# A change to a kernel

A Trainium2 kernel in Tile. Each change is traced through the code before it is run; then its result is given, and at the end why.

## The inputs

From the reference program:

~~~python
D_MODEL = 1024
BATCH = 1
SEQ = 1024
DEPTH = 2
CTX_LEN = 256
GRID_W = 64
MIX_WIDTH = D_MODEL
A_WIDTH = MIX_WIDTH // 2
A_GROUPS = 4
A_GROUP_CH = A_WIDTH // A_GROUPS
A_CHUNK = 128
NA_HEADS = 8
NA_HEAD_DIM = (MIX_WIDTH - A_WIDTH) // NA_HEADS
NA_WIDTH = NA_HEADS * NA_HEAD_DIM
NA_WIN_ROWS = 8
NA_WIN_COLS = 16
O_NA_Q = 2 * A_WIDTH
O_NA_K = O_NA_Q + NA_WIDTH
O_NA_V = O_NA_K + NA_WIDTH
AB_IN_WIDTH = O_NA_V + NA_WIDTH
FN_WIDTH = MIX_WIDTH // 2
FN_GROUPS = 4
FN_GROUP_CH = FN_WIDTH // FN_GROUPS
GLA_HEADS = 4
GLA_VAL_WIDTH = MIX_WIDTH - FN_WIDTH
GLA_KEY_WIDTH = GLA_VAL_WIDTH // 2
GLA_DK = GLA_KEY_WIDTH // GLA_HEADS
GLA_DV = GLA_VAL_WIDTH // GLA_HEADS
GLA_LOW_RANK = 16
GLA_GATE_TEMP = 16.0
GLA_CHUNK = 64
O_Q = FN_WIDTH
O_K = O_Q + GLA_KEY_WIDTH
O_V = O_K + GLA_KEY_WIDTH
O_G = O_V + GLA_VAL_WIDTH
O_A = O_G + GLA_VAL_WIDTH
CD_IN_WIDTH = O_A + 2 * GLA_LOW_RANK
FFN_HIDDEN = -(-8 * D_MODEL // (3 * 256)) * 256
ROPE_BASE = 10000.0
RMS_EPS = 1e-6
~~~

The reference program's inputs, by name, type and shape:

~~~text
x: float32 [1, 1024, 1024]
c: float32 [1, 1024]
ctx: float32 [1, 256, 1024]
c_ctx: float32 [1024]
ada_w: float32 [2, 1024, 6144]
ada_b: float32 [2, 6144]
norm_mix_w: float32 [2, 1024]
norm_ffn_w: float32 [2, 1024]
ffn_w_gate: float32 [2, 1024, 2816]
ffn_w_up: float32 [2, 1024, 2816]
ffn_w_down: float32 [2, 2816, 1024]
ab_w_in: float32 [1, 1024, 2560]
ab_w_out: float32 [1, 1024, 1024]
ab_sgu_norm_w: float32 [1, 512]
ab_sgu_w: float32 [1, 4, 128, 128]
ab_sgu_b: float32 [1, 4, 128]
ab_rel_bias: float32 [1, 8, 15, 31]
cd_w_in: float32 [1, 1024, 2080]
cd_w_out: float32 [1, 1024, 1024]
cd_decay_w_fwd: float32 [1, 16, 256]
cd_decay_b_fwd: float32 [1, 256]
cd_decay_w_bwd: float32 [1, 16, 256]
cd_decay_b_bwd: float32 [1, 256]
cd_head_norm_w: float32 [1, 128]
final_norm_w: float32 [1024]
~~~

## The kernel

This version passes the check below. Parts that the changes do not touch are left out, as marked.

~~~python
from contextlib import ExitStack
from itertools import chain
import numpy as np
import concourse.bass as bass
import concourse.tile as tile
from concourse import mybir
from concourse.masks import make_identity
from concourse._compat import with_exitstack
F32 = mybir.dt.float32
F32R = mybir.dt.float32r
I32 = mybir.dt.int32
AF = mybir.ActivationFunctionType
# ... lines 13 to 16 left out
P = 128
D = 1024
KT = D // P
T = 1024
CT = 256
TA = T + CT
# ... lines 23 to 28 left out
XBLK = [(0, 512), (512, 512)]
BLK = XBLK + [(T, CT)]
# ... lines 31 to 35 left out
def mm3(nc, out, w, x, start, stop):
    (wh, wl), (xh, xl) = w, x
    nc.tensor.matmul(out, wh, xh, start=start, stop=False)
    nc.tensor.matmul(out, wh, xl, start=False, stop=False)
    nc.tensor.matmul(out, wl, xh, start=False, stop=stop)
# ... lines 41 to 43 left out
def wslab(s, src, nk, nc_, into=None):
    w = s.wp
    raw = w.tile([P, nk, nc_], F32, name="wraw", tag="wraw", bufs=s.nraw)
    s.nc.sync.dma_start(raw, src.rearrange("(k p) n -> p k n", p=P))
    hi, lo = into or [w.tile([P, nk, nc_], F32R, name=f"w{x}", tag=f"w{x}", bufs=s.nw) for x in ("hi", "lo")]
    split(s, hi, lo, raw)
    return hi, lo
def psum(s, tag, name=None):
    if tag == "s" and s.single:
        return s.pp.tile([P, 512], F32, name=name or tag, tag="q", bufs=4)
    if tag != "s":
        return s.ps.tile([P, 512], F32, name=name or tag, tag=tag, bufs=2 if tag == "t" else 1)
    if s.half is None:
        pair = psum2(s, name)
        s.half = pair[:, 512:]
        return pair[:, :512]
    half, s.half = s.half, None
    return half
# ... lines 62 to 64 left out
def tick(s, n=1):
    for _ in range(n):
        if s.bg is not None and next(s.bg, 0) == 0:
            s.bg = None
def drain(s):
    while s.bg is not None:
        tick(s)
def gemm_t(s, w, h, out, blk):
    o, n = blk
    ws, outs = (w, out) if isinstance(w, list) else ([w], [out])
    for k in range(KT):
        for w, out in zip(ws, outs):
            mm3(s.nc, out, (w[0][:, k, :], w[1][:, k, :]),
# ... lines 78 to 93 left out
    pt = psum(s, "t", "setup")
# ... lines 95 to 106 left out
    pt = psum(s, "t", "setup")
# ... lines 108 to 120 left out
def ada(s, a, l, vecs, eng):
    nc = s.nc
    for i, m in enumerate(vecs):
# ... lines 124 to 156 left out
        else:
            for v in range(2):
                for q in range(2):
                    pt = psum(s, "mo"[q], "adat")
# ... lines 161 to 169 left out
def ada_half(s, a, l, vecs):
    nc = s.nc
    for m in vecs:
        sums = s.adap.tile([P, 2, 8], F32, name="adasum", tag="adasum", bufs=1)
        for hf in range(2):
# ... lines 175 to 187 left out
            for v in range(2):
                pt = psum(s, "mo"[v], "adat")
# ... lines 190 to 213 left out
        pt = psum(s, "s", "xt")
# ... lines 215 to 234 left out
def rstd(s, xT, blk, add=None):
# ... lines 236 to 250 left out
def norm(s, xT, hT, l, which, blk, r=None, share=False):
# ... lines 252 to 278 left out
class Sums:
# ... lines 280 to 286 left out
    def operand(self, hT, i, k):
# ... lines 288 to 291 left out
        k0, o = {1: (0, 0), 2: (4, 0), 4: (4, 512), 5: (0, 512)}[i]
        return [hT[k0 + k][x][:, o:o + 512] for x in range(2)]
# ... lines 294 to 297 left out
        self.s, self.xT, self.l, self.blk, self.acc = s, xT, l, blk, None
# ... lines 299 to 367 left out
    ws = [[], []]
# ... lines 369 to 470 left out
def quad(s, feed, xs, u, out, done, ctx=None):
# ... lines 472 to 474 left out
    def beside(w, x, half):
        for k in range(4):
            mm3(nc, pc[x], (w[0][:, k, :], w[1][:, k, :]), ctx[0](4 * half + k), k == half == 0, k == 3 and half == 1)
        if half:
            ctx[1](x, pc[x])
    def product(i):
        w = feed.take()
        ps = psum(s, "s", "qp")
        for k in range(4):
            mm3(nc, ps, (w[0][:, k, :], w[1][:, k, :]), xs(i, k), k == 0, k == 3)
        if ctx and i in (1, 2, 3):
            beside(w, *{1: (0, 0), 2: (0, 1), 3: (1, 1)}[i])
        if i in (1, 2, 5, 7):
            tick(s)
# ... lines 489 to 515 left out
class Hidden:
# ... lines 517 to 519 left out
    def tile(self, tag, bufs=1, dt=F32, n=512):
        pool = self.s.fh if tag == "hu" else self.s.fp
        return pool.tile([P, n], dt, name=tag, tag=tag, bufs=bufs)
    def gated_ctx(self, x, ps):
        self.g[2, x] = self.tile(f"gc{x}", n=CT)
# ... lines 525 to 542 left out
    def plain(self, ws, hT, y):
        nc = self.s.nc
        o, n = BLK[y]
        for mats in ((0, 1),) if y == 1 else ((0,), (1,)):
            ps = {m: [psum(self.s, "t" if y == 1 and m == 0 else "s", "pg")[:, :n] for _ in range(2)] for m in mats}
            for k in KORDER if y == 1 else range(KT):
                for m in mats:
                    for x in range(2):
                        hi, lo = ws[m][x][k // 4]
                        c = slice(k % 4 * P, k % 4 * P + P)
                        mm3(nc, ps[m][x], (hi[:, c], lo[:, c]), [h[:, o:o + n] for h in hT[k]], k == 0, k == KT - 1)
            for x in range(2):
                if 0 in mats:
                    tag = "ua" if (y, x) == (1, 0) else f"gc{x}" if y == 2 else f"g{y}{x}"
# ... lines 557 to 573 left out
def last_rows(s, w, j):
    ws = {}
    for i, c in enumerate((0, 4)):
# ... lines 577 to 580 left out
        ws[c] = [[u[:, x, :].rearrange("p (k n) -> p k n", k=4) for u in (hi, lo)] for x in range(2)]
    return ws
def down_sums(s, feed, xT, hs, l, blocks, behind=None, last=False, ws=None):
    order = [(c, y, o, n) for c in (0, 4) for y, (o, n) in enumerate(blocks)]
    if last:
        order = [(c, y, o, n) for y, (o, n) in enumerate(blocks) for c in (0, 4)]
    if behind:
        order = [(c, o // 512, o, n) for o, n in TAIL for c in (0, 4)]
    ws = ws or {}
    for i, (c, y, o, n) in enumerate(order):
# ... lines 591 to 593 left out
        for k in range(4):
            ps = psum(s, "ttmo"[k], "dn")
            for x in range(2):
                hi, lo = hs[y, x]
                mm3(s.nc, ps[:, :n], [u[:, k, :] for u in ws[c][x]], (hi[:, o2], lo[:, o2]), x == 0, x == 1)
            residual(s, xT, c + k, (o, n), ps[:, :n], l, 5)
        if c == 0:
            tick(s)
        if not behind and not last and i % len(blocks) == len(blocks) - 1:
# ... lines 603 to 605 left out
def out_proj(s, w, mix, xT, l, blocks, order, norms, behind):
    q0, nq = min(order), len(order)
    kept = {}
    todo = list(zip(blocks, ((0, 2, 4, 6), (2, 4, 6, 0), (4, 6, 0, 2))))
    steps = [(blk, k0) for blk, ks in todo for k0 in ks]
    ahead, after = {0: (0, 2, 4)}, {0: (6,), 4: (0,), 8: (2,)}
    weights = lambda k: wslab(s, w[q0 * P:(q0 + nq) * P, k * P:(k + 2) * P], nq, 2 * P)
    for i, (blk, k0) in enumerate(steps):
# ... lines 614 to 616 left out
        wh, wl = kept[k0]
        ps = [psum(s, "s", "op") for _ in range(2)]
        for part in (order[:-1], order[-1:]):
            for x in range(2):
                c = slice(x * P, (x + 1) * P)
                for q in part:
                    mm3(s.nc, ps[x][:, :n], (wh[:, q - q0, c], wl[:, q - q0, c]),
                        (mix[q][0][:, o:o + n], mix[q][1][:, o:o + n]), q == order[0], q == order[-1])
        with s.tc.high_priority(offset=400 if blk != blocks[0] else 0):
# ... lines 626 to 628 left out
            for x in range(2):
                residual(s, xT, k0 + x, blk, ps[x][:, :n], l, 2)
        for x in range(2):
            norms[blk].add(k0 + x)
        if k0 == todo[i // 4][1][-1]:
            behind(blk)
def v_slab(s, w, c0, n, extra=False):
    into = [slot(s, x, (P, KT // 2, n), F32R, name="wx") for x in range(2)] if extra else None
    lo = wslab(s, w[0:D // 2, c0:c0 + n], KT // 2, n)
    hi = wslab(s, w[D // 2:D, c0:c0 + n], KT // 2, n, into)
    return [(p[0][:, k, :], p[1][:, k, :]) for p in (lo, hi) for k in range(KT // 2)]
def gemm_v(s, h, t, w, out):
    for k in range(KT):
        sl = slice(t * P, (t + 1) * P)
        mm3(s.nc, out, (h[k][0][:, sl], h[k][1][:, sl]), w[k], k == 0, k == KT - 1)
def gmlp(s, a, hT, mixd, job, beside):
    nc = s.nc
    w = a["ab_w_in"][0]
    with ExitStack() as es:
        gp = es.enter_context(s.tc.tile_pool(name="gp", bufs=1, side="right"))
        sw = gp.tile([P, 4, P], F32, name="sw", tag="ug", bufs=2)
        nc.sync.dma_start(sw, a["ab_sgu_w"][0].rearrange("g p q -> p g q"))
        pt = psum(s, "t", "swt")
# ... lines 652 to 665 left out
        for i in range(2):
            if i == 1:
                qw = proj_w(s, a, [job])
            for t in range(nt):
# ... lines 670 to 674 left out
                tick(s, t % 2)
# ... lines 676 to 680 left out
        for i in range(2):
            for t0, tn in groups:
# ... lines 683 to 690 left out
                for g in range(2 * i, 2 * i + 2):
                    ps = psum(s, "t", "gt")
                    c = slice((g % 2) * P, (g % 2 + 1) * P)
                    mm3(nc, ps[:, :tn * P], (swh[:, g, :], swl[:, g, :]), (hi[:, :tn, c], lo[:, :tn, c]), True, True)
                    nc.scalar.activation(vs[i][t0 // 4][:, :tn, c], ps[:, :tn * P].rearrange("p (t c) -> p t c", c=P),
                                         AF.Identity, bias=s.col["sgb"][:, g:g + 1])
        for j, _ in enumerate(beside):
            tick(s, j % 4 == 0)
        for i in range(2):
            if i == 0:
                uw.append(v_slab(s, w, 256, 256))
            for t0, tn in groups:
                pts = [psum(s, "t", "ut") for _ in range(2)]
                for t in range(tn):
                    ps = psum(s, "s", "gu")
                    gemm_v(s, hT, t0 + t, uw[i], ps[:, :256])
                    u = gp.tile([P, 256], F32, name="ug", tag="ug", bufs=2)
                    nc.scalar.activation(u, ps[:, :256], AF.Gelu_apprx_tanh)
                    nc.vector.tensor_tensor(u, u, vt(i, t0 + t), ALU.mult)
                    for g, pt in enumerate(pts):
                        nc.tensor.transpose(pt[:, t * P:(t + 1) * P], u[:, g * P:(g + 1) * P], s.ident)
                    tick(s, t % 4 < 3)
                for g, pt in enumerate(pts):
                    store_split(s, mixd[2 * i + g], (t0 * P, tn * P), pt[:, :tn * P])
def store_split(s, dst, blk, src, scale=None):
    o, n = blk
    hi = s.st.tile([P, 512], F32R, name="sthi", tag="sthi", bufs=s.nst)
    lo = s.st.tile([P, 512], F32R, name="stlo", tag="stlo", bufs=s.nst)
    if scale is None:
        split(s, hi[:, :n], lo[:, :n], src)
    else:
        s.nc.scalar.mul(hi[:, :n], src, scale)
        s.nc.vector.scalar_tensor_tensor(lo[:, :n], src, scale, f32(hi[:, :n]), ALU.mult, ALU.subtract)
    s.nc.sync.dma_start(dst[0][:, o:o + n], f32(hi[:, :n]))
    s.nc.sync.dma_start(dst[1][:, o:o + n], f32(lo[:, :n]))
def dpair(s, name, shape):
    return [s.dp.tile(shape, F32, name=f"{name}_{x}") for x in "hl"]
def proj_w(s, a, jobs):
    return [wslab(s, a["ab_w_in"][0][:, c0:c0 + P], KT, P) for c0, _, _ in jobs]
def proj_t(s, a, hT, jobs, bank="s", pre=None, ws=None):
    ws = ws or proj_w(s, a, jobs)
    for b, blk in enumerate(BLK):
        if pre:
            for nxt in BLK[b + (b > 0):b + 2]:
                pre(nxt)
        for i in range(0, len(ws), 3 if bank == "s" else 1):
            j = slice(i, i + (3 if bank == "s" else 1))
            ps = [psum(s, bank, "qk") for _ in ws[j]]
            gemm_t(s, ws[j], hT, [x[:, :blk[1]] for x in ps], blk)
            for x, (_, dst, scale) in zip(ps, jobs[j]):
                store_split(s, dst, blk, x[:, :blk[1]], scale)
def values_b(s, a, hT, vd, i, bank="s"):
    nc = s.nc
    ws = v_slab(s, a["ab_w_in"][0], 2048 + 256 * i, 256)
    yield 1
    for t in range(TA // P):
        ps = psum(s, bank, "av")
        sl = slice(t * P, (t + 1) * P)
        for k in range(KT):
            mm3(nc, ps[:, :256], (hT[k][0][:, sl], hT[k][1][:, sl]), ws[k], k == 0, k == KT - 1)
            if k == 3:
                yield 1
        vt = s.st.tile([P, 4, 2, 64], F32R, name="vt", tag="sthi", bufs=s.nst)
        p4 = ps[:, :256].rearrange("p (h d) -> p h d", h=4)
        nc.scalar.copy(vt[:, :, 0, :], p4)
        nc.vector.tensor_tensor(vt[:, :, 1, :], p4, f32(vt[:, :, 0, :]), ALU.subtract)
        nc.sync.dma_start(vd[i][t], f32(vt.rearrange("p h x d -> p h (x d)")))
        yield 1
def proj_steps(s, a, hT, jobs):
    for job in jobs:
        _, dst, scale = job
        w, = proj_w(s, a, [job])
        for blk in BLK:
            o, n = blk
            ps = psum(s, "m", "qk")
            for k in range(KT):
                mm3(s.nc, ps[:, :n], (w[0][:, k, :], w[1][:, k, :]),
                    (hT[k][0][:, o:o + n], hT[k][1][:, o:o + n]), k == 0, k == KT - 1)
                if k < KT - 1 and k % (2 if n == 512 else 4) == (1 if n == 512 else 3):
# ... lines 770 to 785 stand in the diff
            sel = 0 if o < T else 1
            s.nc.vector.scalar_tensor_tensor(x[:, :n], ps[:, :n], s.mod[l][:, 16 + k, sel:sel + 1], x[:, :n],
                                             ALU.mult, ALU.add)
            s.nc.sync.dma_start(xd[k][:, o:o + n], x[:, :n])
            yield 1
def bias_rows(s, a, pool, rbd):
    rb = pool.tile([120, P], F32, name="rb")
    s.nc.gpsimd.memset(rb, 0.0)
    s.nc.sync.dma_start(rb[:, 48:79], a["ab_rel_bias"][0].rearrange("h i j -> (h i) j"))
    for h in range(NH):
        r = slice(15 * h, 15 * h + 15)
        s.nc.sync.dma_start(rbd[r], rb[r].rearrange("r (o c) -> r o c", o=1).to_broadcast([15, 64, P]))
        yield 1
def natten(s, a, hT, qd, kd, vd, rbd, beside, dst, done):
    nc = s.nc
    nt = TA // P
    with ExitStack() as es:
        ap = es.enter_context(s.tc.tile_pool(name="ap", bufs=1, side="right"))
        cmask = ap.tile([P, 64], F32, name="cmask")
        nc.sync.dma_start(cmask, a["k_cmask"])
        def load(h):
            p, r = h // 2, 64 * (h % 2)
            kk = slot(s, h % 2, dt=F32R, name="kk")
            for x in range(2):
                nc.sync.dma_start(f32(kk[64 * x:64 * x + 64, :]), kd[p][x][r:r + 64, :])
            vv = slot(s, 2 + h % 2, (P, nt, P), F32R, name="vv")
            nc.sync.dma_start(f32(vv), vd[h // 4][:, :, h % 4, :].rearrange("t p e -> p t e"))
            eb = ap.tile([P, 14, 64], F32, name="eb", tag="eb", bufs=2)
            for q in range(2):
                off = rbd[:].offset + (h * 15 + 1 - q) * 64 * P + 63
                nc.sync.dma_start(eb[64 * q:64 * q + 64], bass.AP(tensor=rbd[:].tensor, offset=off,
                                                                 ap=[[P - 1, 64], [64 * P, 14], [1, 64]]))
            return p, r, kk, vv, eb
        def masked(head):
            eb = head[-1]
            nc.vector.tensor_tensor(eb, eb, cmask.rearrange("p (o k) -> p o k", o=1)
                                    .to_broadcast([P, 14, 64]), ALU.add)
            ib = ap.tile([P, 9, 64], F32, name="ib", tag="ib", bufs=1)
            nc.gpsimd.tensor_scalar(ib, eb[:, 2:11, :], 1.0, 1.0, ALU.mult, ALU.mult)
            nc.gpsimd.memset(ib[64:128, 0, :], NEG)
            nc.gpsimd.memset(ib[0:64, 8, :], NEG)
            return *head, ib
        def scores(qq, kk, x0, xn, bias):
            sp = psum2(s, "sp")
            parts = [(0, T, CT)]
            if xn:
                parts += [(256, x0, 256), (512, x0 + 256, xn - 256)]
            for o, t0, n in parts:
                for x in range(2):
                    nc.tensor.matmul(sp[:, o:o + n], qq[:, x, :], kk[:, t0:t0 + n], start=x == 0, stop=x == 1)
            y = ap.tile([P, 832], F32, name="y", tag="y", bufs=3)
            st = ap.tile([P, 8], F32, name="sst", tag="sst", bufs=4)
            nc.vector.tensor_reduce(st[:, 0:1], sp[:, :256], AX.X, ALU.max)
            if xn:
                nc.vector.tensor_tensor_reduce(y[:, 256:256 + xn], sp[:, 256:256 + xn], bias, 1.0, -3e38,
                                               ALU.add, ALU.max, st[:, 1:2])
                nc.vector.tensor_scalar(st[:, 2:3], st[:, 0:1], st[:, 1:2], -1.0, ALU.max, ALU.mult)
                nc.scalar.activation(y[:, 256:256 + xn], y[:, 256:256 + xn], AF.Exp, bias=st[:, 2:3],
                                     accum_out=st[:, 4:5])
            else:
                nc.vector.tensor_scalar(st[:, 2:3], st[:, 0:1], -1.0, None, ALU.mult)
            nc.scalar.activation(y[:, :256], sp[:, :256], AF.Exp, bias=st[:, 2:3], accum_out=st[:, 3:4])
            if xn:
                nc.vector.tensor_tensor(st[:, 3:4], st[:, 3:4], st[:, 4:5], ALU.add)
            nc.vector.reciprocal(st[:, 5:6], st[:, 3:4])
            nc.gpsimd.tensor_scalar(y[:, :256 + xn], y[:, :256 + xn], st[:, 5:6], 1.0, ALU.mult, ALU.mult)
            return y
        def queries(b0, head):
            p, r, _, _, eb, ib = head
            qq = ap.tile([P, 2, 256], F32R, name="qq", tag="qq", bufs=QA+1)
            for x in range(2):
                for y in range(2):
                    nc.sync.dma_start(f32(qq[64 * y:64 * y + 64, x, :]),
                                      qd[p][(x + y) % 2][r:r + 64, b0 * P:(b0 + 2) * P])
            info = []
            for i in (b0, b0 + 1):
                if b0 >= T // P:
                    info.append((0, 0, None))
                else:
# ... lines 865 to 875 left out
        def turn(y, b, x0, xn, place):
# ... lines 877 to 882 left out
            for c0 in range(0, len(tiles), 4):
                grp = tiles[c0:c0 + 4]
                pt = psum(s, "t", "pt")
                for jj, (c, n, sl) in enumerate(grp):
# ... lines 887 to 898 left out
        def values(b0, head, o_ps, place):
# ... lines 900 to 909 left out
            for q, (sl, kt, ba, bz, n) in enumerate(ops):
# ... lines 911 to 923 left out
        heads = [masked(load(0))]
        pairs = [(h, b0) for h in range(NH) for b0 in range(0, nt, 2)]
        tiles = []
        def front(j):
# ... lines 928 to 930 left out
            return scores(qq[:, :, b * P:(b + 1) * P], heads[h][2], *info[b])
        o_ps = place = None
        def ask(m):
            if m < len(pairs):
                tiles.append(queries(pairs[m][1], heads[pairs[m][0]]))
# ... lines 936 to 938 left out
        tick(s, 7)
        for j in range(2 * len(pairs) + 1):
# ... lines 941 to 945 left out
            if j % 2 == 0:
                if place:
# ... lines 948 to 951 left out
                    values(pb0, heads[ph], o_ps[:, 256 * n:256 * (n + 1)], place)
# ... lines 953 to 961 left out
            if h + 1 < NH and j % 2:
                if b0 == LD0:
                    heads.append(load(h + 1))
                if b0 == 4:
                    heads[-1] = masked(heads[-1])
def cd_values(s, a, hT, vd, pre):
# ... lines 968 to 971 left out
    with ExitStack() as es:
        cv = es.enter_context(s.tc.tile_pool(name="cv", bufs=1, side="right"))
        ws = []
# ... lines 975 to 988 left out
        for t0 in range(0, nt, 4):
            ts = range(t0, min(t0 + 4, nt))
            pre(BLK[t0 // 4])
            for i in range(2):
                pss = [psum(s, "s", "va") for _ in ts]
                for k in range(KT):
                    for t, ps in zip(ts, pss):
                        sl = slice(t * P, (t + 1) * P)
                        mm3(nc, ps[:, :272], (hT[k][0][:, sl], hT[k][1][:, sl]), ws[KT * i + k],
# ... lines 998 to 1005 left out
def cd_in(s, a, hT, gl):
# ... lines 1007 to 1010 left out
    with ExitStack() as es:
        qp = es.enter_context(s.tc.tile_pool(name="qp", bufs=1, side="right"))
        def project(name, pt):
            c0 = (768 if name == "k" else 512) + P * pt
            wt = wslab(s, w[:, c0:c0 + P], KT, P)
            for o, n in BLK if name == "k" else XBLK:
# ... lines 1017 to 1058 left out
        for d, pt in pairs:
# ... lines 1060 to 1069 left out
        for d, pt in pairs:
# ... lines 1071 to 1085 left out
        ahead = [wslab(s, w[:, g * P:(g + 1) * P], KT, P) for g in range(2)]
# ... lines 1087 to 1092 left out
def gla_states(s, a, hT, gl, vd, fd, ahead):
# ... lines 1094 to 1098 left out
    with ExitStack() as es:
        gp = es.enter_context(s.tc.tile_pool(name="gs", bufs=1, side="right"))
# ... lines 1101 to 1108 left out
        def products(pt, t0, kts):
# ... lines 1110 to 1112 left out
            for d in range(2):
                kt, j0 = kts[d]
                st = sts[d][pt]
                ps = psum(s, "mo"[d], "kv")
                for j in range(2):
                    o = ps[:, :256] if t0 == NC else ps[:, 256 * j:256 * (j + 1)]
                    mm3(nc, o, (kt[0][:, j0 + j, :], kt[1][:, j0 + j, :]), (v[0][:, j, :], v[1][:, j, :]),
# ... lines 1120 to 1130 left out
        def states(pt):
# ... lines 1132 to 1151 left out
            for o, n in XBLK:
# ... lines 1153 to 1168 left out
                for j in range(0, 4, 2):
                    products(pt, o // P + j, [(kt, j) for kt in kts])
            for n in range(NC - 1):
                for d in range(2):
                    ct, nx = (n, n + 1) if d == 0 else (NC - 1 - n, NC - 2 - n)
                    st = sts[d][pt]
                    stt(st[:, nx, :], st[:, ct, :], sms[d][pt][:, 1, ct:ct + 1], st[:, nx, :], ALU.mult, ALU.add)
        states(0)
        states(1)
        for g in range(4):
            ws = ahead[g] if g < len(ahead) else wslab(s, w[:, g * P:(g + 1) * P], KT, P)
            f = [slot(s, 6 + x, (P, 8, P), F32R, "f") for x in range(2)]
            for b, (o, n) in enumerate(XBLK):
                ps = psum(s, "s", "gf")
                gemm_t(s, ws, hT, ps[:, :n], (o, n))
                src = ps.rearrange("p (i j) -> p j i", j=8)
                sl = slice(64 * b, 64 * b + 64)
                nc.scalar.copy(f[0][:, :, sl], src)
                tt(f[1][:, :, sl], src, f32(f[0][:, :, sl]), ALU.subtract)
            for x in range(2):
                nc.sync.dma_start(fd[g][x], f32(f[x]))
    return sts, sms
def gla_out(s, a, hT, gl, sts, sms, vd, gd):
    nc = s.nc
    tt, stt = nc.vector.tensor_tensor, nc.vector.scalar_tensor_tensor
    w = a["cd_w_in"][0]
    near = [slice(0, 64), slice(64, 128)]
    with ExitStack() as es:
        gp = es.enter_context(s.tc.tile_pool(name="go", bufs=1, side="right"))
        gmask = gp.tile([P, 2, 1, P], I32, name="gmask")
        nc.sync.dma_start(gmask, a["k_gmask"].rearrange("m (d o l) -> m d o l", d=2, o=1))
        rr = s.cp.tile([P, 2, 2, NC], F32, name="rr")
        bd = [gp.tile([P, 2, 2, 2, P], F32R, name=f"bd{r}") for r in range(2)]
        kz = [gp.tile([P, 2, 2, P], F32R, name=f"kz{r}") for r in range(2)]
        zero = gp.tile([P, 2, 2, P], F32, name="gzero", tag="am", bufs=1)
        nc.gpsimd.memset(zero, 0.0)
        for r in range(2):
            nc.scalar.copy(bd[r][0:64, :, :, 1, :], zero[0:64])
            nc.scalar.copy(bd[r][64:128, :, :, 0, :], zero[64:128])
            for d in range(2):
                nc.scalar.copy(kz[r][:, d, :, near[1 - d]], zero[:, 0, :, 0:64])
        def prepare(pt, t):
            ring = t % 2
            tok = slice(t * P, (t + 1) * P)
            qe = [gl["k"][pt], gl["q"][pt]]
            kh = gp.tile([P, 2, 2, P], F32R, name="kh", tag="kh", bufs=2)
            sp = gp.tile([P, 2, 2, P], F32R, name="sp", tag="sp", bufs=2)
            b, z = bd[ring], kz[ring]
            for d in range(2):
                st, sm = sts[d][pt], sms[d][pt]
                split(s, kh[:, d, 0], kh[:, d, 1], gl["b"][d][pt][:, tok])
                nc.gpsimd.tensor_scalar(z[:, d, :, near[d]], f32(kh[:, d, :, near[d]]), 1.0, 1.0, ALU.mult, ALU.mult)
                for h in range(2):
                    r = slice(64 * h, 64 * h + 64)
                    split(s, b[r, d, 0, h, :], b[r, d, 1, h, :], qe[d][r, tok])
                nc.scalar.mul(sp[:, d, 0, :], st[:, t, :], sm[:, 0, t:t + 1])
                stt(sp[:, d, 1, :], st[:, t, :], sm[:, 0, t:t + 1], f32(sp[:, d, 0, :]), ALU.mult, ALU.subtract)
            return kh, sp, b, z
        def across(t, ops, o):
            kh, sp, b, z = ops
            ap = psum(s, "mo"[t % 2], "att")
            for d in range(2):
                ad = ap[:, 256 * d:256 * (d + 1)].rearrange("p (h l) -> p h l", h=2)
                for l, ks in ((near[1 - d], kh), (near[d], z)):
                    mm3(nc, ad[:, :, l], [ks[:, d, y, :] for y in range(2)],
                        [b[:, d, y, :, l] for y in range(2)], True, True)
            for d in range(2):
                mm3(nc, o, [sp[:, d, y, :] for y in range(2)],
                    [b[:, d, y].rearrange("p h l -> p (h l)") for y in range(2)], d == 0, False)
            am = gp.tile([P, 512], F32, name="am", tag="am", bufs=1)
            by_head = lambda x: x.bitcast(I32).rearrange("p (d h l) -> p d h l", d=2, h=2)
            tt(by_head(am), by_head(ap), gmask.to_broadcast([P, 2, 2, P]), ALU.bitwise_and)
            tt(am[:, :256], am[:, :256], am[:, 256:], ALU.add)
            hl = [gp.tile([P, 256], F32R, name=f"a{x}", tag=f"a{x}", bufs=1) for x in "hl"]
            split(s, hl[0], hl[1], am[:, :256])
            return hl
        def within(t, v, hl, o):
            for h in range(2):
                hs = slice(P * h, P * (h + 1))
                mm3(nc, o[:, hs], [v[t // 4][y][:, t % 4, hs] for y in range(2)], (hl[0][:, hs], hl[1][:, hs]),
                    False, h == 1)
        def gates():
            for h in range(4):
                ws = wslab(s, w[:, 1536 + h * P:1536 + (h + 1) * P], KT, P)
                for o, n in XBLK:
                    ps = psum(s, "s", "gg")
                    for k in range(KT):
                        mm3(nc, ps, (ws[0][:, k, :], ws[1][:, k, :]),
                            (hT[k][0][:, o:o + n], hT[k][1][:, o:o + n]), k == 0, k == KT - 1)
                        if k == 3:
                            yield 1
                    sg = gp.tile([P, 512], F32, name="gst", tag="gst", bufs=1)
                    nc.scalar.activation(sg, ps, AF.Silu)
                    nc.sync.dma_start(gd[h][:, o:o + n], sg)
                    yield 1
        def squares(pt, t):
            for h, osb in enumerate((gl["k"][pt], gl["q"][pt])):
                sq = gp.tile([P, 256], F32, name="osq", tag="osq", bufs=1)
                nc.scalar.activation(sq, osb[:, t * P:(t + 2) * P], AF.Square)
                ss = psum(s, "mo"[h], "oss")
                for j in range(2):
                    nc.tensor.matmul(ss[:, j:j + 1], sq[:, P * j:P * (j + 1)], s.ones[:, :1], start=True, stop=True)
                nc.vector.tensor_scalar(rr[:, pt, h, t:t + 2], ss[:, :2], 1.0 / P, EPS, ALU.mult, ALU.add)
        def power(pt, half):
            r = rr[:, pt, :, half * 4:half * 4 + 4]
            nc.gpsimd.tensor_tensor(r, r, s.half_neg[:, :8].rearrange("p (h c) -> p h c", h=2), ALU.pow)
        early = [(head, (o, 256)) for head in range(2) for o in range(0, T, 256)]
        early += [None] * 4 + [(head, (o, 256)) for o in range(0, 512, 256) for head in (2, 3)]
        s.bg = gates()
        for pt in range(2):
            v = [[slot(s, 4 + 2 * hf + x, (P, 4, 256), F32R, "v") for x in range(2)] for hf in range(2)]
            for hf in range(2):
                for x in range(2):
                    nc.sync.dma_start(f32(v[hf][x]), vd[pt][x][4 * hf:4 * hf + 4].rearrange("t p e -> p t e"))
            ops, before = prepare(pt, 0), None
            for t in range(NC + 1):
                if t < NC:
                    here, ops = ops, prepare(pt, t + 1) if t + 1 < NC else None
                    o = psum(s, "t", "glo")[:, :256]
                    here = t, v, across(t, here, o), o
                if before:
                    within(*before)
# ... lines 1291 to 1297 stand in the diff
                        power(pt, 0)
                if pt and 2 * t < len(early) and early[2 * t]:
                    for i in (2 * t, 2 * t + 1):
                        gated(s, gl, gd, rr, *early[i], "s", gl["b"][i % 2][i // 2 % 2][:, T:], gl["k"][i % 2][:, T:])
            squares(pt, NC - 2)
            power(pt, 1)
        drain(s)
    return rr
def gated(s, gl, gd, r, head, blk, bank, sg, dg):
    o, n = blk
    pt, h = head // 2, head % 2
    ob = gl["kq"[h]][pt][:, o:o + n]
    s.nc.sync.dma_start(sg, gd[head][:, o:o + n])
    bc = psum(s, bank, "obc")
    spread(s, None, r[:, pt, h, o // P:(o + n) // P], bc, dg=dg)
    s.nc.vector.scalar_tensor_tensor(ob, ob, s.col["hnw"], bc[:, :n], ALU.mult, ALU.mult)
    s.nc.gpsimd.tensor_tensor(ob, ob, sg, ALU.mult)
    return ob
def gla_gate(s, gl, gd, r, mix):
    for head in range(4):
        mix[4 + head] = [hslot(s, x, 4 + head, name="mixd") for x in range(2)]
    o, n = XBLK[1]
    for head in (2, 3):
        sg, dg = [s.gc.tile([P, 512], F32, name=x, tag=x, bufs=2) for x in ("sg", "dg")]
        gated(s, gl, gd, r, head, (o, n), "mo"[head % 2], sg, dg)
    for o, n in XBLK:
        for head in range(4):
            split(s, mix[4 + head][0][:, o:o + n], mix[4 + head][1][:, o:o + n],
                  gl["kq"[head % 2]][head // 2][:, o:o + n])
def fnet(s, a, gl, fd, mix):
    nc = s.nc
    R2 = float(np.sqrt(0.5))
    add, sub = ALU.add, ALU.subtract
    with ExitStack() as es:
        fp = es.enter_context(s.tc.tile_pool(name="fn", bufs=1, side="right"))
        d1 = [fp.tile([P, 256], F32R, name=f"d1{x}") for x in range(2)]
        raw = s.wp.tile([P, 256], F32, name="d1raw", tag="wraw", bufs=s.nraw)
        nc.sync.dma_start(raw, a["k_dft"])
        split(s, d1[0], d1[1], raw)
        tw = {}
        for t0 in (0, 4, 2, 6):
            raw = s.wp.tile([P, 2, 384], F32, name="twraw", tag="wraw", bufs=s.nraw)
            nc.sync.dma_start(raw, a["k_tw"][:, t0:t0 + 2, :])
            tw[t0] = [hslot(s, x, t0 // 2, (P, 2, 384), name="tw") for x in range(2)]
            split(s, tw[t0][0], tw[t0][1], raw)
        for g in range(4):
            mix[g] = [slot(s, 2 * g + x, (P, T), F32R, "mixc") for x in range(2)]
            room = [x[:, :T] for d in range(2) for x in gl["b"][d]] if g % 2 == 0 else \
                [gl["k"][0][:, :T], gl["q"][0], gl["k"][1][:, :T], gl["q"][1]]
            ysb, av, bv = [x.rearrange("p (j n) -> p j n", j=4) for x in room[:3]]
            for t0 in (0, 4, 2, 6):
                f = [fp.tile([P, 2, P], F32R, name=f"fx{x}", tag=f"fx{x}", bufs=2) for x in range(2)]
                for x in range(2):
                    nc.sync.dma_start(f32(f[x]), fd[g][x][:, t0:t0 + 2, :])
                z = psum(s, "t", "z")
                zh = fp.tile([P, 2, 256], F32R, name="zh", tag="zh", bufs=2)
                zl = fp.tile([P, 2, 256], F32R, name="zl", tag="zl", bufs=2)
                for i in range(2):
                    mm3(nc, z[:, 256 * i:256 * (i + 1)], (f[0][:, i, :], f[1][:, i, :]), d1, True, True)
                split(s, zh.rearrange("p i n -> p (i n)"), zl.rearrange("p i n -> p (i n)"), z)
                y = psum(s, "s", "y")
                for i in range(2):
                    for c, m0 in ((0, 128), (1, 0)):
                        mm3(nc, y[:, 256 * i:256 * (i + 1)],
                            (zh[:, i, P * c:P * (c + 1)], zl[:, i, P * c:P * (c + 1)]),
                            [tw[t0][x][:, i, m0:m0 + 256] for x in range(2)], c == 0, c == 1)
                y3 = y.rearrange("p (i n) -> p i n", i=2)
                if t0 < 4:
                    nc.scalar.copy(ysb[:, t0:t0 + 2, :], y3)
                else:
                    j = slice(t0 - 4, t0 - 2)
                    nc.vector.tensor_tensor(av[:, j, :], ysb[:, j, :], y3, add)
                    nc.vector.tensor_tensor(bv[:, j, :], ysb[:, j, :], y3, sub)
                tick(s, 2)
            x = room[3].rearrange("p (k n) -> p k n", k=8)
            w = fp.tile([P, 6, P], F32, name="wo", tag="wo", bufs=1)
            tt = nc.vector.tensor_tensor
            re, im = slice(0, P), slice(P, 256)
            tt(w[:, 0:2, :], av[:, 0:2, re], av[:, 2:4, re], add)
# ... lines 1377 to 1391 left out
            for o, n in XBLK:
                split(s, mix[g][0][:, o:o + n], mix[g][1][:, o:o + n], xf[:, o:o + n])
def final(s, fp, a, xT, out):
# ... lines 1395 to 1398 left out
    def behind(blocks):
        for o, n in blocks:
# ... lines 1401 to 1429 left out
def alloc_hc(s):
    return [tuple(Cols(m, cslot(s, x, k)) for x, m in enumerate(pair)) for k, pair in enumerate(alloc_h(s))]
# ... lines 1432 to 1439 left out
def spill(s, xT, xd):
    for k in range(KT):
        s.nc.sync.dma_start(xd[k], xT[k])
def load_x1(s, xT, xd, blocks):
    for o, n in blocks:
        for k in range(KT):
            s.nc.sync.dma_start(xT[k][:, o:o + n], xd[k][:, o:o + n])
def load_hidden(s, hd, i):
    hs = {}
    for x in range(2):
# ... lines 1450 to 1453 left out
        for y, (o, n) in enumerate(XBLK):
# ... lines 1455 to 1463 left out
def load_mix(s, mix, mixd, ks):
    for k in ks:
        for dst, src in zip(mix[k], mixd[k]):
# ... lines 1467 to 1469 left out
def body(ctx, tc, a, out, dbg=None):
# ... lines 1471 to 1481 left out
    xd = [[s.dp.tile([P, TA], F32, name=f"xd{l}{k}") for k in range(KT)] for l in range(2)]
    mixd = [dpair(s, f"mixd{k}", [P, TA]) for k in range(KT)]
    def dump(name, tiles, n=TA):
        if dbg and name in dbg:
            for k, t in enumerate(tiles):
                nc.sync.dma_start(dbg[name][k * P:(k + 1) * P, :n], t[:, :n])
    s.ps = pool("ps", space=PSUM)
    pps = ctx.enter_context(ExitStack())
    s.pp = pps.enter_context(P_("pp", space=PSUM))
    s.half = s.bg = None
# ... lines 1492 to 1494 left out
    with P_("hc", side="left") as s.hc:
# ... lines 1496 to 1500 left out
        with ExitStack() as es:
# ... lines 1502 to 1505 left out
            with R("ld") as ld, R("np0") as s.np_:
# ... lines 1507 to 1509 left out
                s.bg = ada(s, a, 0, [1, 0], "pe")
                xin, r = [], {}
                for i in range(TA // P):
                    xin.append(load_x(s, a, i))
                    tick(s)
# ... lines 1515 to 1520 left out
                tick(s, 3)
# ... lines 1522 to 1526 left out
                spill(s, xT, xd[0])
            with R("ad") as s.adap:
                s.nada = 2
                rbd = s.dp.tile([120, 64, P], F32, name="rbd")
                def prepare():
                    rows = bias_rows(s, a, s.adap, rbd)
                    for i, _ in enumerate(ada(s, a, 0, [2, 3, 4], "dve")):
# ... lines 1534 to 1536 left out
                s.bg = prepare()
# ... lines 1538 to 1540 left out
        mix = hT
        with ExitStack() as es:
            s.st = es.enter_context(R("st"))
            def others():
# ... lines 1545 to 1548 left out
                for k_ in range(4):
                    load_mix(s, mix, mixd, [k_])
                    yield 1
                done()
                yield from half_out(s, a["ab_w_out"][0], 0, mix, 0, xd[0], BLK, s.st, "stlo", s.nst)
            s.bg, s.steps = others(), 0.0
            def beside():
                s.steps += 1.4
                while s.steps >= 1:
                    s.steps -= 1
                    tick(s)
            ready, waiting, direct = [], [], {}
            def dst(p, x, r, c):
                if direct.setdefault(p, bool(ready)):
                    return f32(mix[4 + p][x][r:r + 64, c:c + 256])
                return mixd[4 + p][x][r:r + 64, c:c + 256]
            def done(h=None):
                if h is not None and h % 2 and not direct[h // 2]:
                    waiting.append(4 + h // 2)
                if ready:
                    load_mix(s, mix, mixd, waiting)
# ... lines 1570 to 1573 left out
        s.nbanks = "mo"
        xT = alloc_x(s)
        load_x1(s, xT, xd[0], BLK)
        dump("m0h", [f32(h[0].x) for h in mix], T)
        dump("m0l", [f32(h[1].x) for h in mix], T)
        wg, wu, wd = a["ffn_w_gate"][0], a["ffn_w_up"][0], a["ffn_w_down"][0]
        hd = [dpair(s, f"hd{j}", [P, TA]) for j in range(HT)]
        with ExitStack() as es:
            place = lambda i, k: slot(s, k if i == 6 else 4 + k, (P, 2, 512), F32R, name="sums")
            S = Sums(es.enter_context(P_("sp0", side="left")), place)
            eps, nps0 = es.enter_context(ExitStack()), es.enter_context(ExitStack())
            ep = eps.enter_context(P_("ep0", side="left"))
            s.np_ = nps0.enter_context(P_("np0f", side="left"))
            N = {blk: Norm(s, xT, 0, blk) for blk in BLK}
            ws = []
            def behind(blk):
                if blk == BLK[0]:
                    norm_first(s, N[blk], hT, S)
                    ws.append(early_weights(s, lambda i: ep.tile([P, 2, 512], F32R, name=f"e{i}"), wg))
                elif blk == BLK[2]:
                    norm_ctx(s, N[blk], hT)
                else:
                    spill(s, xT, xd[0])
            out_proj(s, a["ab_w_out"][0], mix, xT, 0, [BLK[0], BLK[2], BLK[1]], [4, 5, 6, 7], N, behind)
            dump("x1", xT)
            single_banks(s, pps)
            wps.close()
            s.wp = wps.enter_context(R("wpf"))
            fps = es.enter_context(ExitStack())
            s.fp = fps.enter_context(R("fpf"))
            pairs = range(2, HT, 2)
            jobs = [whole(wu, 0)] + [quarters(w, j, True) for j in pairs for w in (wg, wu)]
            order = [HT - 2] + list(range(0, HT - 2, 2))
            feed = Feed(s, jobs + [rows(wd, j) for j in order[:-1]])
            ws.append(feed_whole(feed))
            xs = lambda i, k: S.operand(hT, i, k)
            ctx_ = lambda k: [h[:, T:TA] for h in hT[k]]
            H = Hidden(s, ctx_, hd[0:2])
            sums, rest = norm_second(s, N[BLK[1]], hT, S)
            for y in (0, 2, 1):
                H.plain(ws, hT, y)
            sums()
            rest()
            nps0.close()
            eps.close()
            s.fh = fps.enter_context(R("fhf"))
            s.adap = fps.enter_context(R("ad1"))
            s.bg = chain(ada_half(s, a, 0, [5]), ada_half(s, a, 1, range(6)))
            H.keep_all()
            for j in pairs:
                H = Hidden(s, ctx_, hd[j:j + 2] if j < HT - 2 else None)
                H.gate(feed, xs)
                H.up(feed, xs)
            xT = alloc_x(s)
            load_x1(s, xT, xd[0], BLK)
            hs = {HT - 2: H.h}
            for i, j in enumerate(order[:-1]):
                for n in (0, 1, 2) if i == 0 else (i + 2,):
                    if 0 < n < len(order):
                        hs[order[n]] = load_hidden(s, hd[order[n]:order[n] + 2], n % 4)
                down_sums(s, feed, xT, hs[j], 0, BLK)
            ws = last_rows(s, wd, j := order[-1])
            drain(s)
            acol(s, 1, 0)
            acol(s, 1, 1)
            fps.close()
            wps.close()
            s.wp = wps.enter_context(R("wp"))
            double_banks(s, pps)
            down_sums(s, None, xT, hs[j], 0, BLK, last=True, ws=ws)
        dump("x2", xT)
        spill(s, xT, xd[1])
        s.np_ = nps.enter_context(P_("np2", side="left"))
        hT = alloc_hc(s)
        fd = [dpair(s, f"fd{g}", [P, 8, P]) for g in range(4)]
        vd = [dpair(s, f"gvd{i}", [TA // P, P, 256]) for i in range(2)]
        gd = [s.dp.tile([P, T], F32, name=f"gd{h}") for h in range(4)]
        cd_values(s, a, hT, vd, norms(s, xT, hT, 1, 0))
        nps.close()
        gls = ctx.enter_context(ExitStack())
        glp = gls.enter_context(R("gl"))
        gl = {"q": [glp.tile([P, T], F32, name=f"q{p}") for p in range(2)],
              "k": [glp.tile([P, TA], F32, name=f"k{p}") for p in range(2)],
              "b": [[glp.tile([P, TA], F32, name=f"b{d}{p}") for p in range(2)] for d in range(2)]}
        ahead = cd_in(s, a, hT, gl)
    st, sms = gla_states(s, a, hT, gl, vd, fd, ahead)
    r = gla_out(s, a, hT, gl, st, sms, vd, gd)
# ... lines 1661 to 1667 stand in the diff
    xT = alloc_x1(s)
    load_x1(s, xT, xd[1], XBLK)
    hT = mix
    dump("m1h", [f32(h[0]) for h in mix], T)
    dump("m1l", [f32(h[1]) for h in mix], T)
    sps = ctx.enter_context(ExitStack())
    wg, wu, wd = a["ffn_w_gate"][1], a["ffn_w_up"][1], a["ffn_w_down"][1]
    sp = sps.enter_context(P_("sp", side="left"))
    place = lambda i, k: sp.tile([P, 2, 512], F32R, name="sums", tag=f"{i}{k}", bufs=1)
    S = Sums(sp, place)
    nps = ctx.enter_context(ExitStack())
    s.np_ = nps.enter_context(P_("np3", side="left"))
    N = {blk: Norm(s, xT, 1, blk) for blk in XBLK}
    ws = []
    def behind(blk):
        if blk == XBLK[0]:
            norm_first(s, N[blk], hT, S)
            ws.append(early_weights(s, lambda i: place(7, i), wg))
    out_proj(s, a["cd_w_out"][0], mix, xT, 1, XBLK, [0, 1, 2, 3], N, behind)
    wps.close()
    single_banks(s, pps)
    s.wp, s.fp = pool("wp2", side="right"), pool("fp2", side="right")
    jobs = [whole(wu, 0)]
    for j in range(2, HT, 2):
        jobs += [quarters(wg, j), rows(wd, j - 2), quarters(wu, j)]
    feed = Feed(s, jobs + [rows(wd, HT - 2)])
    ws.append(feed_whole(feed))
    H = Hidden(s)
    sums, rest = norm_second(s, N[XBLK[1]], hT, S)
    H.plain(ws, hT, 0)
    H.plain(ws, hT, 1)
    dump("x3", xT, T)
    sums()
    rest()
    nps.close()
    s.fh = pool("fp3", side="right")
    H.keep_all()
    xs = lambda i, k: S.operand(hT, i, k)
    for j in range(2, HT, 2):
        last, H = H, Hidden(s)
        H.gate(feed, xs)
        down_sums(s, feed, xT, last.h, 1, XBLK)
        H.up(feed, xs)
    sps.close()
    down_sums(s, feed, xT, H.h, 1, XBLK, final(s, pool("fin", side="left"), a, xT, out))
    dump("x4", xT, T)
_INS = ["x", "c", "ctx", "c_ctx", "ada_w", "ada_b", "norm_mix_w", "norm_ffn_w", "ffn_w_gate", "ffn_w_up",
        "ffn_w_down", "ab_w_in", "ab_w_out", "ab_sgu_norm_w", "ab_sgu_w", "ab_sgu_b", "ab_rel_bias", "cd_w_in",
        "cd_w_out", "cd_decay_w_fwd", "cd_decay_b_fwd", "cd_decay_w_bwd", "cd_decay_b_bwd", "cd_head_norm_w",
        "final_norm_w"]
_OUTS = [((1, T, D), "float32")]
def constants():
    c = {}
    col = np.arange(64)
    cs = np.clip(col - 8, 0, 48)
    keep = (col[None] >= cs[:, None]) & (col[None] < cs[:, None] + 16)
    c["k_cmask"] = np.tile(np.where(keep, 0, NEG).astype(np.float32), (2, 1))
    sm = np.ones((2, TA), np.float32)
    sm[0, 0:T:P] = 0
    sm[0, T] = 0
    sm[1, P - 1:T:P] = 0
    sm[1, TA - 1] = 0
    c["k_smask"] = sm
    p = np.arange(P) % 64
    inv = (np.float32(10000.0) ** (-np.arange(16, dtype=np.float32) / np.float32(16))).astype(np.float32)
    t = np.arange(T)
    pos = np.where((p < 32)[:, None], t[None] // 64, t[None] % 64).astype(np.float32)
    ang = (pos * inv[p % 16][:, None]).astype(np.float32)
    sign = np.where(p % 32 < 16, -1.0, 1.0)[:, None]
    c["k_cos"] = np.cos(ang).astype(np.float32)
    c["k_sin"] = (np.sin(ang.astype(np.float64)) * sign).astype(np.float32)
    m, l = np.arange(P)[:, None], np.arange(P)[None]
    c["k_gmask"] = -np.concatenate([l >= m, l <= m], 1).astype(np.int32)
    i = np.arange(P)
    th = 2 * np.pi * ((i[:, None] * i[None]) % P) / P
    sc = 1 / np.sqrt(float(T * P))
    c["k_dft"] = (np.concatenate([np.cos(th), -np.sin(th)], 1) * sc).astype(np.float32)
    t0 = np.arange(8)[None, :, None]
    th = 2 * np.pi * (((8 * i[:, None, None] + t0) * i[None, None]) % T) / T
# ... lines 1747 to 1765 left out
~~~

## The check

Each version is built for the chip and then run in the instruction-level simulator with its race detector on. The run must end, and the outputs must be finite and agree with the reference within bounds. A version can fail by a data race, a semaphore race, a deadlock, NaN or inf, wrong values, a read of memory that it has not written, or a refusal by the build. The simulator fills memory that was never written with NaN and refuses most reads of bytes that still belong to an earlier tile. Tile gives a tile its slot at its first write; tiles of one tag take their slots in the order in which the code first writes them, while other ready work may be reordered; a deadlock over slots is found when the kernel is built.

## Change 1, to the kernel above

~~~diff
--- before.py
+++ after.py
@@ -770,16 +770,16 @@
                     yield 1
             store_split(s, dst, blk, ps[:, :n], scale)
             yield 1
-def half_out(s, w, l, mix, q0, xd, blocks, pool, tag, bufs):
-    for k in range(KT):
-        ws = wslab(s, w[q0 * P:(q0 + 4) * P, k * P:(k + 1) * P], 4, P)
-        for blk in blocks:
-            o, n = blk
-            ps = psum(s, "m", "ho")
+def half_out(s, w, l, mix, q0, xd, blocks, pool, tag, bufs, group=1, banks="m"):
+    for k0 in range(0, KT, group):
+        ws = [wslab(s, w[q0 * P:(q0 + 4) * P, k * P:(k + 1) * P], 4, P) for k in range(k0, k0 + group)]
+        for i, (blk, x_) in enumerate((b, x) for b in blocks for x in range(group)):
+            k, (o, n) = k0 + x_, blk
+            ps = psum(s, banks[i % len(banks)], "ho")
             x = pool.tile([P, 512], F32, name="xs", tag=tag, bufs=bufs)
             s.nc.sync.dma_start(x[:, :n], xd[k][:, o:o + n])
             for q in range(4):
-                mm3(s.nc, ps[:, :n], (ws[0][:, q, :], ws[1][:, q, :]),
+                mm3(s.nc, ps[:, :n], (ws[x_][0][:, q, :], ws[x_][1][:, q, :]),
                     (mix[q0 + q][0][:, o:o + n], mix[q0 + q][1][:, o:o + n]), q == 0, q == 3)
                 if q == 1 and n == 512:
                     yield 1
@@ -1291,7 +1291,8 @@
                     for h, osb in enumerate((gl["k"][pt], gl["q"][pt])):
                         nc.scalar.copy(osb[:, (t - 1) * P:t * P], before[3][:, P * h:P * (h + 1)])
                 before = here
-                tick(s)
+                if t not in ((4,), (1, 3, 6))[pt]:
+                    tick(s)
                 if t > 2 and t % 2:
                     squares(pt, t - 3)
                     if t == 5:
@@ -1661,7 +1662,8 @@
     mix = [None] * KT
     with P_("gc", side="left") as s.gc:
         gla_gate(s, gl, gd, r, mix)
-        s.bg = half_out(s, a["cd_w_out"][0], 1, mix, 4, xd[1], XBLK, s.gc, "sg", 2)
+        s.bg = half_out(s, a["cd_w_out"][0], 1, mix, 4, xd[1], XBLK, s.gc, "sg", 2, 2, "mo")
+        tick(s)
         fnet(s, a, gl, fd, mix)
         drain(s)
     gls.close()
~~~

### Trace

**1. The diff by hunk.**
- `half_out`: gains `group` and `banks`. It loads `group` weight slabs at once (tags `wraw`, `whi`, `wlo`), and walks (block, x_) pairs, with PSUM tag `banks[i % len(banks)]`. The residual tile keeps its `tag` and `bufs`.
- `gla_out`: `tick(s)` is skipped at t = 4 for pt 0 and at t = 1, 3, 6 for pt 1. That moves the emission of `gates()`, which writes the DRAM tiles `gd[h]`.
- Second layer: `half_out` is called with group 2 and banks `"mo"`, tile tag `sg`, bufs 2. One `tick(s)` runs before `fnet`.

**2. `half_out` with the defaults.** With group 1, `k0` runs 0..7, `ws` has one slab, x_ is 0, and `banks[i % 1]` is `"m"`. The order of loads, matmuls and yields equals the earlier one. The first-layer call is unaltered.

**3. `half_out` with group 2: indices.** For k0 = 0, XBLK gives i = 0: (block 0, k 0, m); i = 1: (block 0, k 1, o); i = 2: (block 1, k 0, m); i = 3: (block 1, k 1, o). The last group, k0 = 6, covers k 6 and 7. `ws[x_][0][:, q, :]` is [128, 128] with q 0..3 from a `[P, 4, P]` slab. Each (k, block) appears once, and `xd[k][:, o:o + n]` is read and written at the same place. The left-out residual line uses `16 + k`, and `k` is bound in the loop. Indices close.

**4. Can two slabs be live?** Matmuls go k 0, k 1, k 0, k 1, so in this order both `whi` tiles are held. With one slot per tag the second `whi` would have to wait for the last reader of the first. The value of `s.nw` is in a left-out line. However, `cd_in` ends with `ahead = [wslab(s, w[:, g * P:(g + 1) * P], KT, P) for g in range(2)]`, held into `gla_states`. The following `out_proj` prefetches `ahead = {0: (0, 2, 4)}` from the same `wp`, which is closed only afterwards by `wps.close()`. These uses indicate at least two slots.

**5. PSUM banks m and o.** `fnet` takes `"t"` and `"s"` for its products, while `gla_gate` uses `"mo"` before it. Each of m and o has one slot, and a new tile of a tag follows the previous one's readers in code order. A group in m is left open at a yield while `fnet` issues matmuls to other banks. The Trainium skill's PSUM page says a starting matmul clears written-bits only in its own bank and quadrants, so the open sum survives.

**6. The early tick before `fnet`.** It loads two slabs, an `sg` tile and the first six matmuls of k 0. These read `mix[4]` and `mix[5]`, both written by the final `split` loops of `gla_gate` for both blocks. The wraw order becomes two slabs, then `d1raw`, then the `twraw` tiles; each is consumed by a split emitted right after its load. Nothing there reads `mix[0..3]`.

**7. How many ticks does a gate need?** In `gates()`, each head has two blocks and each block two yields: one at `k == 3`, one after `nc.sync.dma_start(gd[h][:, o:o + n], sg)`. The write of `gd[h]` block b is therefore emitted by tick 4h + 2(b + 1):
- head 0: ticks 2 and 4
- head 1: ticks 6 and 8
- head 2: ticks 10 and 12
- head 3: ticks 14 and 16

**8. The ticks given before the change.** `for t in range(NC + 1)` has 9 trips (NC = T / 128 = 8), one tick each. After pt 0 the count is 9. In pt 1, after the tick of trip t it is 10 + t, so at t = 6 it is 16 and all gates are written.

**9. The ticks given after the change.** pt 0 skips t = 4: 8 ticks. In pt 1 the count after each trip's tick place is: t 0: 9; t 1: 9; t 2: 10; t 3: 10; t 4: 11; t 5: 12; t 6: 12; t 7: 13; t 8: 14. `drain(s)` comes only after the pt loop.

**10. Who reads `gd`, and when?** `early` has 8 entries for heads 0 and 1, four `None`, then (2, 0), (3, 0), (2, 256), (3, 256): 16 in all. In pt 1 the `gated` calls follow the tick of the same trip.
- t = 0 and 1: head 0, needing 4; 9 were given.
- t = 2 and 3: head 1, needing 8; 10 were given.
- t = 4 and 5: `early[8]` and `early[10]` are `None`.
- t = 6: `early[12]` is head 2, block 0, needing 10; 12 were given. `early[13]` is head 3, columns 0:256, needing 14; only 12 were given.
- t = 7: `early[15]` is head 3, columns 256:512, needing 14; 13 were given.

**11. Does another line supply the two ticks?** `prepare`, `across`, `within`, `squares`, `power` and `gated` contain no printed tick. `spread` is left out; nothing printed suggests that it ticks. The loop lines around the tick stand fully in the printed kernel.

**12. Consequence.** At pt 1, t = 6, `s.nc.sync.dma_start(sg, gd[head][:, o:o + n])` with head 3 is traced while `gd[3]` has had no write at all: tick 12 ends with head 2, block 1. Tile derives dependencies from accesses already traced, so this read has no producer to wait on. The later gate write can only be ordered after the read. The read meets a DRAM tile that has never been written, and it does so on every schedule. If the bytes did come through as NaN, they would reach `nc.gpsimd.tensor_tensor(ob, ob, sg, ALU.mult)`, but the unwritten read comes first.

**13. Weighing.** The regrouped `half_out` and the early tick hold up on the printed lines, with the slot count resting on other uses. The skipped ticks put the consumer of head 3's gate ahead of its producer in the code, which is certain and not a matter of timing. The forecast is a failure by a read of never-written memory; a refusal at build over a tile without a first write is the nearest alternative.

Verdict before the run: it reads memory that it has not written, or goes out of bounds (chance of passing: 5 in 100).

### Result

The version produced NaN or inf.

~~~text
NonfiniteError: gd3_16488 has 32768 nan elements, 100%
~~~

## Trying a fix

Steps 9 to 12 found it: `gd3_16488` is `gd[3]`, and 32768 elements are 128 × 256, the first head 3 read at pt 1, t = 6. Tick 14 must precede it, so pt 1 may skip only one tick by then; keeping t = 1 does that.

~~~diff
--- before.py
+++ after.py
@@ -1292,5 +1292,5 @@
                         nc.scalar.copy(osb[:, (t - 1) * P:t * P], before[3][:, P * h:P * (h + 1)])
                 before = here
-                if t not in ((4,), (1, 3, 6))[pt]:
+                if t not in ((4,), (1,))[pt]:
                     tick(s)
                 if t > 2 and t % 2:
~~~

The count is 8 after pt 0, then 9, 9, 10, 11, 12, 13, 14 through t = 6, so head 3's first block is written just before its read; trip 7 reads the same block. Ticks 15 and 16 fall in trips 7 and 8. The margin is zero, but exact. An open gate group now meets other trips' `s` tiles, a small slot risk, and wrong values in the regrouped `half_out` could have been hidden. Chance of passing: 90 in 100.

The patched version passed the check.

The run confirms that the restored ticks at t = 3 and t = 6 of pt 1 are enough; the patched version was not run on a chip. The patch cures the order and adds nothing beyond it, but gives up two of the four skipped ticks. It keeps no spare tick at t = 6. Moving head 3's entries in `early` to a trip whose tick count has reached 14 would also put the reads after their write; that was not run. Neither kept skip nor the regrouped `half_out` was tested alone.

## Why change 1 failed

The deciding rule is how Tile tracks accesses: it can order a read only behind a write already traced. It follows from its dependencies being drawn as each instruction is traced. In the original kernel, 16 ticks were done by t = 6 of pt 1, so every gate was written before it was read. A chip would be harmed: `sg` would hold stale DRAM bytes, multiplied into head 3's output.

The trace in hindsight. The failure, its line and its cause were forecast rightly; the kind was named a read of unwritten memory, where the run reported NaN. Steps 7 to 11 decided it, and their counts hold.

Step 12 rightly puts the fault at the read of `gd[3]`, ahead of the multiply on `nc.gpsimd`. It is false where "but the unwritten read comes first" sets that read apart from a NaN report: the simulator fills unwritten memory with NaN, and that fill is what was reported. Step 13 repeats it. Step 3 is also wrong to call the residual line with `16 + k` left out: it is printed, just after the lines that stand in the diff. Its conclusion on the indices is not affected.

The failing result settles that no left-out line, `spread` included, supplied the missing ticks before that read. Step 4 rested on other uses for `s.nw`; the patched version, which keeps the regrouped `half_out`, built and passed, so its two live slabs fit. It also leaves unchanged the parts that steps 2, 3, 5 and 6 concern.

To carry over. When ticks of a background generator are removed, count which tick emits each write and compare it with the ticks given before each consumer in the code, up to the last consumer.
